# A change to a kernel

A Trainium2 kernel in raw Bass. Each change is traced through the code before it is run; then its result is given, and at the end why.

## The inputs

From the reference program:

~~~python
D_MODEL = 1024
BATCH = 1
SEQ = 1024
DEPTH = 1
DEC_BATCH = 1
DEC_SEQ = 512
PAST_LEN = 128
HEAD_DIM = 64
NA_HEADS = 8
WG_HEADS = 8
WG_KV_HEADS = 2
WG_GROUP = WG_HEADS // WG_KV_HEADS
NA_WIDTH = NA_HEADS * HEAD_DIM
WG_WIDTH = WG_HEADS * HEAD_DIM
WG_KV_WIDTH = WG_KV_HEADS * HEAD_DIM
MIX_WIDTH = NA_WIDTH + WG_WIDTH
IN_WIDTH = 3 * NA_WIDTH + WG_WIDTH + 2 * WG_KV_WIDTH
D_FF = -(-8 * D_MODEL // (3 * 256)) * 256
GRID_W = 64
NA_WIN_ROWS = 8
NA_WIN_COLS = 16
N_META = 16
WINDOW = 128
BLOCK = 128
T5_BUCKETS = 32
T5_MAX_DIST = 128
EPS = 1e-6
NEG_INF = -1e30
SPLITS = (NA_WIDTH, 2 * NA_WIDTH, 3 * NA_WIDTH, 3 * NA_WIDTH + WG_WIDTH,
          3 * NA_WIDTH + WG_WIDTH + WG_KV_WIDTH)
kernel_name = "hybrid_na_swa_encoder"
_drawn_inputs = setup_inputs
def setup_inputs(seed: int = 0) -> dict:
    key = jax.random.key(seed)
    ks = jax.random.split(key, 20)
    f32 = jnp.float32
    def nrm(k, shape, scale):
        return jax.random.normal(k, shape, f32) * scale
    def gain(k, shape):
        return 1.0 + 0.02 * jax.random.normal(k, shape, f32)
    return {
        "x_prompt": nrm(ks[0], (BATCH, SEQ, D_MODEL), 1.0),
        "x_sample": nrm(ks[1], (DEC_BATCH, DEC_SEQ, D_MODEL), 1.0),
        "meta_tokens": nrm(ks[2], (N_META, D_MODEL), 1.0),
        "t5_table": nrm(ks[3], (T5_BUCKETS, WG_HEADS), 0.1),
        "norm1_g": gain(ks[4], (DEPTH, D_MODEL)),
        "w_in": nrm(ks[5], (DEPTH, D_MODEL, IN_WIDTH), D_MODEL ** -0.5),
        "qn_a_g": gain(ks[6], (DEPTH, HEAD_DIM)),
        "kn_a_g": gain(ks[7], (DEPTH, HEAD_DIM)),
        "rpb_a": nrm(ks[8], (DEPTH, NA_HEADS, 2 * NA_WIN_ROWS - 1, 2 * NA_WIN_COLS - 1), 0.1),
        "qn_b_g": gain(ks[9], (DEPTH, HEAD_DIM)),
        "kn_b_g": gain(ks[10], (DEPTH, HEAD_DIM)),
        "sink_b": nrm(ks[11], (DEPTH, WG_HEADS), 0.5),
        "outn_a_g": gain(ks[12], (DEPTH, NA_WIDTH)),
        "outn_b_g": gain(ks[13], (DEPTH, WG_WIDTH)),
        "w_out": nrm(ks[14], (DEPTH, MIX_WIDTH, D_MODEL), MIX_WIDTH ** -0.5),
        "norm2_g": gain(ks[15], (DEPTH, D_MODEL)),
        "w_gate": nrm(ks[16], (DEPTH, D_MODEL, D_FF), D_MODEL ** -0.5),
        "w_up": nrm(ks[17], (DEPTH, D_MODEL, D_FF), D_MODEL ** -0.5),
        "w_down": nrm(ks[18], (DEPTH, D_FF, D_MODEL), D_FF ** -0.5),
    }
def setup_inputs(seed=0):
    import zlib
    import numpy as np
    out = dict(_drawn_inputs(seed))
    spreads = {}
    factors = {'qn_a_g': 4.822,
     'kn_a_g': 5.285,
     'qn_b_g': 4.968,
     'kn_b_g': 4.933,
     'sink_b': 8.0,
     'outn_a_g': 15.765,
     'outn_b_g': 15.586,
     'norm2_g': 5.117,
     't5_table': 3.443,
     'rpb_a': 3.094}
    for name, (base, spread) in spreads.items():
        noise = np.random.default_rng([zlib.crc32(name.encode()), seed]).standard_normal(out[name].shape)
        drawn = base * np.exp(spread * noise) if base else spread * noise
        out[name] = __import__('jax').numpy.asarray(drawn.astype(out[name].dtype))
    for name, factor in factors.items():
        out[name] = (out[name] * factor).astype(out[name].dtype)
    return out
~~~

## The kernel

This version passes the check below. Parts that the changes do not touch are left out, as marked.

~~~python
from contextlib import ExitStack
import numpy as np
import concourse.bass as bass
from concourse import mybir
F32 = mybir.dt.float32
F32R = mybir.dt.float32r
ALU = mybir.AluOpType
ACT = mybir.ActivationFunctionType
P = 128
D = 1024
KT = D // P
SEG = 512
NSEG = 3
NA = 8
HD = 64
META = 16
# ... lines 17 to 46 left out
def hybrid_encoder_layer(nc, x_prompt, x_sample, meta_tokens, t5_table, norm1_g, w_in, qn_a_g, kn_a_g,
# ... lines 48 to 53 left out
    def at(name, shape, dtype, offset):
        size = 4
        for s in shape[1:]:
            size *= s
        assert offset % 32 == 0 and BASE + offset + size <= END, (name, offset, size)
        return nc.alloc_sbuf_tensor_at(name, list(shape), dtype, offset=BASE + offset)
    class Region:
        def __init__(self, offset):
            self.offset = offset
        def __call__(self, name, shape, dtype=F32):
            t = at(name, shape, dtype, self.offset)
# ... lines 65 to 70 left out
    ident = r("ident", [P, P])
# ... lines 72 to 83 left out
    qm = r("qm", [P, NSEG, KT, SEG])
    qm_at = [small + g * KT * SEG * 4 for g in range(NSEG)]
    spare = at("spare", [P, SLOTS, 2 * SEG], F32, r.offset)
# ... lines 87 to 113 left out
    raw = [s(f"raw{i}", [P, SEG + META]) for i in range(2)]
# ... lines 115 to 133 left out
    sq_kv = at("sq_kv", [P, SEG], F32, s.offset)
# ... lines 135 to 145 left out
    rt_kv = at("rt_kv", [P, SEG], F32, s.offset)
    rinv_q = s("rinv_q", [P, 2 * SEG])
    assert BASE + s.offset <= END
    s = Region(qm_at[2] + KT * SEG * 4)
    woh, wol = s("woh", [P, KT, D], F32R), s("wol", [P, KT, D], F32R)
    msh = [s(f"msh{i}", [P, KT, P], F32R) for i in range(2)]
    msl = [s(f"msl{i}", [P, KT, P], F32R) for i in range(2)]
    assert v_at + 3 * 10240 <= s.offset and s.offset + 2 * D * 4 <= v_at + 4 * 10240
    wo_early = [at(f"wo_early{k}", [P, D], F32, (early_at if k < 2 else s.offset) + k % 2 * D * 4)
                for k in range(4)]
# ... lines 156 to 161 stand in the diff
    y_at -= y_at % 32
    assert s.offset <= y_at
    y = at("y", [P, 12, D], F32, y_at)
    raw_at = y_at - KT * 2 * P * 4
    assert s.offset <= raw_at
    graw = at("graw", [P, KT, 2 * P], F32, raw_at)
    s = Region(qm_at[2] + KT * SEG * 4)
    mvh, mvl = s("mvh", [P, 7, 4, 2 * P], F32R), s("mvl", [P, 7, 4, 2 * P], F32R)
    sth, stl = s("sth", [P, 7, 4, P], F32R), s("stl", [P, 7, 4, P], F32R)
    draw0, dh0, dl0 = s("draw0", [P, D]), s("dh0", [P, D], F32R), s("dl0", [P, D], F32R)
    dl1_at = s.offset
    dl1 = s("dl1", [P, D], F32R)
    sum4 = s("sum4", [P, 4, P])
    assert s.offset <= raw_at
    s = Region(y_at + 4 * D * 4)
    uraw = s("uraw", [P, KT, 2 * P])
    t_at = s.offset
    act_f = s("act_f", [P, 2, SEG])
    acth, actl = s("acth", [P, 2, SEG], F32R), s("actl", [P, 2, SEG], F32R)
    e1, u2, u5 = (s(n, [P, 2 * P]) for n in ("e1", "u2", "u5"))
# ... lines 182 to 188 stand in the diff
    table_a = nc.dram_tensor("table_a", [2, 3, NA, P, WIN], F32, kind="Internal").ap()
    table_b = nc.dram_tensor("table_b", [3, NA, P, KEYS], F32, kind="Internal").ap()
    y_dram = nc.dram_tensor("y_dram", [8, P, D], F32, kind="Internal").ap()
    rt_dram = nc.dram_tensor("rt_dram", [16, 16, P], F32, kind="Internal").ap()
    ht_dram = nc.dram_tensor("ht_dram", [P, KT, SEG], F32, kind="Internal").ap()
    with ExitStack() as ctx:
        bank = [ctx.enter_context(nc.psum_tensor(f"bank{i}", [P, 512], F32)) for i in range(8)]
        def sem(name):
            return ctx.enter_context(nc.semaphore(name))
# ... lines 198 to 289 left out
        mix_add = sem("mix_add")
# ... lines 291 to 293 left out
        turned2_out = sem("turned2_out")
# ... lines 295 to 297 left out
        turned2 = sem("turned2")
# ... lines 299 to 306 left out
        act_lo = sem("act_lo")
        y_add = sem("y_add")
        y_spilled = [sem(f"y_spilled{i}") for i in range(4)]
        y_again = [sem(f"y_again{t}") for t in range(4)]
        stored = [sem(f"stored{t}") for t in range(4)]
        s_done = sem("s_done")
# ... lines 313 to 319 left out
        prod = sem("prod")
# ... lines 321 to 323 left out
        def wait(eng, s, v):
            if not isinstance(v, int) or v > 0:
                eng.wait_ge(s, v)
        def waits_apart(eng, *waits):
            for s, v in waits:
                wait(eng, s, v)
# ... lines 330 to 341 left out
        for i, name in enumerate(order):
# ... lines 343 to 365 left out
        def turn_banks(g):
            return (bank[6], bank[7]) if g == 0 else (bank[2], bank[3])
# ... lines 368 to 381 left out
        def units(g, kind, slot):
            if g == 0 and kind != "q":
                return [(0, SEG // 2, bank[slot], bank[4 + slot]),
                        (SEG // 2, SEG // 2 + META, bank[2 + slot], bank[5])]
            return [(0, SEG, bank[slot], bank[4 + slot])]
# ... lines 387 to 392 left out
        def v_turns(g, kind):
            v = raw[1]
            if kind == "kvb" or g == 2:
                return [(v[:, t * P:(t + 1) * P], P, bank[6], t * P) for t in range(4)]
            return [(v[:, t * 64:(t + 1) * 64], 64, bank[6 + t // 4], (t % 4) * P) for t in range(8)]
        def v_dests(g, kind, i):
            c = 8 if kind == "kvb" else i * 2
            out = []
            if kind == "kvb":
                t0 = 0 if g == 2 else 4 * g
                parts = [(bank[6], 0, P, t0)]
            elif g == 2:
                parts = [(bank[6], 0, P, 0)]
            else:
                parts = [(bank[6 + j], 64 * g, 64, 4 * j) for j in range(2)]
# ... lines 408 to 439 left out
        class Head:
# ... lines 441 to 461 left out
            def q_parts(self):
                out = []
                for j, g in enumerate(SEGS[self.seq]):
# ... lines 465 to 496 left out
            def o_bank(self, half):
                return bank[self.o_banks + half]
            def o_parts(self, half, part):
# ... lines 500 to 504 left out
                for j, g in enumerate(SEGS[self.seq]):
# ... lines 506 to 511 left out
            def scale_parts(self):
                out = []
                for j, g in enumerate(SEGS[self.seq]):
# ... lines 515 to 548 left out
        PASS = NF // 2
        LAST = NSEG * PASS
        def cycles(eng, body):
            for g in range(NSEG):
# ... lines 553 to 557 left out
        X, Y, Z, W = (bank[i][:, 0:2 * P] for i in (0, 1, 2, 3))
        SLOT_BANK = (X, Y, Z, X, W, Z, W)
        SLOT_FRESH = (0, 1, 2, 4, 5)
        A21_OR_S2, S1 = (bank[i][:, :].rearrange("p (k c) -> p k c", c=P) for i in (7, 6))
        S_NEEDED = {1: 4, 2: 3, 4: 2, 5: 4}
        ST_POOL = (0, 3, 4, 5, 6)
        T_NEEDED = {1: 4, 2: 4, 4: 6, 6: 8}
        def quarters(raw):
            return {(i, j): raw[:, 4 * j:4 * j + 4, P * i:P * i + P] for i in range(2) for j in range(2)}
        def standing(raw, i):
            a = quarters(raw)
# ... lines 569 to 571 left out
        def moving(g, i):
            t1, t2, t3, t4 = (t[:, :, :] for t in tsum[g])
# ... lines 574 to 577 left out
        DOWN_BANK = (bank[4], bank[5])
        def down_tiles(g, q):
            if q == PASS - 1 and g == NSEG - 1:
# ... lines 581 to 584 left out
        def _(sp):
# ... lines 586 to 614 left out
            def lay_out_a0(c):
                R, W = GEO["prompt"]
# ... lines 617 to 646 left out
            with nc.allow_non_contiguous_dma("bias rows of 31 and per-head gains"):
                sp.dma_start(ident[:, :], c_ident).then_inc(ident_in, 16)
# ... lines 649 to 651 left out
                for j, g_ in enumerate((qn_a_g, kn_a_g, qn_b_g, kn_b_g)):
# ... lines 653 to 657 left out
                for j, g_ in enumerate((outn_a_g, outn_b_g)):
# ... lines 659 to 673 left out
                for q, seq in enumerate(("prompt", "sample")):
                    R, W = GEO[seq]
# ... lines 676 to 700 left out
            def bias_load(h):
                H = Head(h)
                head = H.p * 2 + H.hh
                if H.group == "A":
                    if h % 16 == 0:
                        sp.wait_ge(table_a_out[h // 16], 16 * H.cols)
                    else:
                        wait(sp, bias_ready, max(H.rows_free, h // 16 * 16))
# ... lines 709 to 735 left out
            def lay_out_a1(c):
                R, W = GEO["sample"]
# ... lines 738 to 789 left out
            def ffn_load(raw, cols, s_in, c):
                sp.dma_start(raw[:, :, :], cols[:, :, bass.ds(c * 2 * P, 2 * P)]).then_inc(s_in, 16)
# ... lines 792 to 804 left out
            def ffn_cycle(c, g, q):
                last = q == PASS - 1 and g == NSEG - 1
                column = 0 if q == PASS - 1 else c - PASS * g + 1
                if not last:
                    sp.wait_ge(st_lo_pool, c * 10 + 5)
                    ffn_load(graw, gate_cols, gate_in, column)
# ... lines 811 to 816 left out
                if not last:
                    sp.wait_ge(st_lo_pool, c * 10 + 10)
                    ffn_load(uraw, up_cols, up_in, column)
                if q == 0 and g == 0:
                    sp.wait_ge(turned2, 24)
                    for i in (2, 3):
                        sp.wait_ge(y_spilled[i], 32)
# ... lines 824 to 836 left out
            ffn_load(graw, gate_cols, gate_in, 0)
            for t in range(4, 12):
                sp.wait_ge(mix_add, 2 * t + 2)
                sp.dma_start(y_dram[t - 4], y[:, t, :]).then_inc(y_spilled[(t - 4) // 2], 16)
                if t == 7:
                    sp.wait_ge(y_spilled[0], 32)
                    sp.wait_ge(xn2_done, 6)
                    ffn_load(uraw, up_cols, up_in, 0)
            cycles(sp, ffn_cycle)
            store_y(NSEG - 1)
            for t in range(4):
                sp.wait_ge(stored[t], 16 * NSEG)
        @blk.gpsimd
        def _(pool):
# ... lines 851 to 897 left out
            def meta_values(h):
                H = Head(h)
                wait(pool, o_done, H.bd_free // GROUP)
                for j, src in enumerate((vmh, vml)):
# ... lines 902 to 916 left out
            def keep_meta(g):
                pool.wait_ge(expd, GROUP * g + GROUP)
                wait(pool, m_turned, g - 1)
# ... lines 920 to 922 left out
            def attention(seq):
# ... lines 924 to 933 left out
                for h in range(first, end):
# ... lines 935 to 946 left out
                    if first < h < end - ahead:
                        pool.wait_ge(bias_ready, h + ahead + 1)
                        wait(pool, meta_kept, H.first // GROUP + 1 if H.nt > GROUP else 0)
# ... lines 950 to 978 left out
            def standing_low(n, raw, i):
                pool.wait_ge(st_hi, n * 7 + i + 1)
                pool.tensor_tensor(stl[:, i, :, :], standing(raw, i), f32(sth[:, i, :, :]), ALU.subtract
                                   ).then_inc(st_lo_pool, 1)
# ... lines 983 to 985 left out
                    pool.tensor_tensor(dl[j][:, :], draw[j][:, :], f32(dh[j][:, :]), ALU.subtract).then_inc(down_lo, 1)
            def ffn_cycle(c, g, q):
                if q != 0 or g:
                    down_low(c - 1)
                for i in ST_POOL:
                    standing_low(c * 2 + 1, uraw, i)
                if q != PASS - 1 or g != NSEG - 1:
                    for i in ST_POOL:
# ... lines 994 to 1000 stand in the diff
        @blk.scalar
        def _(act):
            def norm_root(m, rows, x):
                wait(act, ss_done, m)
                act.activation(junk1[0:rows], x, ACT.Square, accum_out=ssq[0:rows, m:m + 1]).then_inc(ss_done, 1)
                act.wait_ge(ss_done, m + 1)
                act.activation(rms[0:rows, m:m + 1], ssq[0:rows, m:m + 1], ACT.Sqrt, bias=eps[0:rows, :],
                               scale=1.0 / D).then_inc(rms_done, 1)
            def norm():
                tiles = norm_tiles()
                def evac(m, rows, c0):
                    for b in range(2):
                        act.wait_ge(turned, 2 * m + b + 1)
                        src = bank[2 * (m % 2) + b][:, 0:4 * rows].rearrange("p (k c) -> p k c", c=rows)
# ... lines 1015 to 1040 left out
            def take_out(g, H):
# ... lines 1042 to 1049 left out
                elif g:
                    act.wait_ge(*((normed, 13 * g) if slot == 0 else (v_turned, 5 * g)))
                if is_normed(H):
                    sq = squares(g, kind)[0]
                    for u0, w, b, _ in us:
                        act.activation(raw[slot][:, u0:u0 + w], b[:, 0:w], ACT.Copy)
# ... lines 1056 to 1060 left out
                for j, (_, _, b, _) in enumerate(us):
                    src, dst = b[:, 0:n], raw[1][:, j * n:(j + 1) * n]
                    if kind == "kv":
                        W, rows = (16 if g == 2 else 8), n // GRID
                        src = src.rearrange("p (r t c) -> p t r c", r=rows, c=W)
                        dst = raw[1][:, 0:SEG].rearrange("p (t r c) -> p t r c", r=8, c=W)
# ... lines 1067 to 1074 left out
            def root(g, H):
# ... lines 1076 to 1078 left out
                if kind == "q":
                    if H >= 2:
                        act.wait_ge(normed, normed_of(g, H - 2))
                    elif g:
                        wait(act, k_lo, 5 * g)
                else:
                    wait(act, k_lo, value_of(g, H) - 1)
# ... lines 1086 to 1089 left out
            def value_high(g, H):
# ... lines 1091 to 1094 left out
                if g == 0:
                    op = act.activation(vmh[:, (value_of(g, H) - 1) * P:value_of(g, H) * P], bank[5][:, 0:P],
# ... lines 1097 to 1123 left out
            def project(g):
                for H in range(18):
# ... lines 1126 to 1134 left out
                    elif g == 1:
# ... lines 1136 to 1146 left out
                    elif H >= 2 and half_step(H - 2)[0] != "q" and slot == 0:
                        key_high(g, H - 2)
                    elif g == 1 and H == 0:
# ... lines 1150 to 1166 left out
            def raise_p(n):
# ... lines 1168 to 1170 left out
                wait(act, pv_done, n // 2 - RING + 1)
                act.activation(turned_to(pth, n), bank[2 + n % 2][:, 0:k * P].rearrange("p (k c) -> p k c", c=P),
                               ACT.Copy).then_inc(p_hi, 1)
            def raise_meta(g):
                act.wait_ge(m_turned, g + 1)
                act.wait_ge(p_turned, min(GROUP * g + 6, 128 if g < 32 else 192))
                wait(act, o_done, g - 1)
                act.activation(pmhl[0:64, g % 2, :], bank[3][0:64, WIN:WIN + P], ACT.Copy).then_inc(m_hi, 1)
# ... lines 1179 to 1194 left out
            def attention(seq):
# ... lines 1196 to 1198 left out
                for n in range(n0, n1 + 8):
# ... lines 1200 to 1207 left out
                    if pair is not None:
# ... lines 1209 to 1211 left out
                        wait(act, rt_stored, 16 * pair)
                        act.activation(rt_sb[0:rows, :], bank[2][0:rows, WIN:WIN + P], ACT.Copy
# ... lines 1214 to 1249 left out
            def group_root(i, slot, first=False):
                act.wait_ge(o_ss, i * 2 + slot + 1)
                if not first:
                    act.wait_ge(mix_add, (i - 1) * 4 + slot * 2 + 2)
                act.activation(group_rms[slot][:, :], bank[6][:, 0:2], ACT.Sqrt, bias=eps[:, :], scale=2.0 / D
# ... lines 1255 to 1258 left out
            def mix_ss(i, slot, first=False):
                tile_ = i * 2 + slot
                act.wait_ge(mix_add, i * 4 + slot * 2 + 2)
                if not first:
                    act.wait_ge(y_root, tile_)
                act.activation(junk2[:, :], y[:, bass.ds(tile_, 1), :].rearrange("p o c -> p (o c)"), ACT.Square,
                               accum_out=ssq[:, bass.ds(tile_, 1)]).then_inc(y_ss, 1)
                act.wait_ge(y_ss, tile_ + 1)
                act.activation(rms[:, bass.ds(tile_, 1)], ssq[:, bass.ds(tile_, 1)], ACT.Sqrt, bias=eps[:, :],
                               scale=1.0 / D).then_inc(y_root, 1)
            def mix_out(i, slot):
                for b in range(2):
                    act.wait_ge(turned2, i * 4 + slot * 2 + b + 1)
                    act.activation(mix_tile(i, slot)[:, 4 * b:4 * b + 4, :],
                                   bank[4 + b][:, :].rearrange("p (k c) -> p k c", c=P), ACT.Copy
                                   ).then_inc(turned2_out, 1)
# ... lines 1275 to 1283 left out
            for slot in range(2):
                mix_split(1, slot)
                mix_group(1, slot)
                mix_ss(0, slot, slot == 0)
            act.wait_ge(o_scaled, 16)
            with act.Fori(2, 5) as i:
                for slot in range(2):
                    mix_split(i, slot)
                    mix_group(i, slot)
                    mix_ss(i - 1, slot)
                    mix_out(i - 2, slot)
            for slot in range(2):
                mix_split(5, slot)
                if slot == 0:
                    mix_group(5, 0)
                else:
                    group_square(5, 1)
                mix_ss(4, slot)
                mix_out(3, slot)
            group_root(5, 1)
            def standing_high(n, raw, i):
                if i in S_NEEDED:
                    act.wait_ge(s_done, n * 4 + S_NEEDED[i])
                wait(act, prod, n * 7 + i - 6)
                act.activation(sth[:, i, :, :], standing(raw, i), ACT.Copy).then_inc(st_hi, 1)
            def moving_high(g, i):
                if i in T_NEEDED:
                    act.wait_ge(t_done, 8 * g + T_NEEDED[i])
                wait(act, prod, 14 * PASS * g + i - 6)
                act.activation(mvh[:, i, :, :], moving(g, i), ACT.Copy).then_inc(mv_hi, 1)
            def block21(n, raw, s_in, c):
                act.wait_ge(s_in, (c + 1) * 16)
                wait(act, st_lo_dve, n * 2)
                act.activation(A21_OR_S2, quarters(raw)[1, 0], ACT.Copy).then_inc(a21_out, 1)
            def down_high(c):
                act.wait_ge(down_in, (c + 1) * 32)
                wait(act, down_mm, c * 8)
                for j in range(2):
                    act.activation(dh[j][:, :], draw[j][:, :], ACT.Copy).then_inc(down_hi, 1)
            def first_product(n):
                act.wait_ge(prod, n * 7 + 1)
                wait(act, comb, n * 5 - 4)
                act.activation(e1[:, :], X, ACT.Copy).then_inc(e_done, 1)
            def silu(at_, src, s, v):
                act.wait_ge(s, v)
                act.activation(hidden(*at_), src, ACT.Silu).then_inc(silu_done, 1)
            def act_high(c):
                wait(act, down_mm, c * 8)
                for j in range(2):
                    act.wait_ge(m_done, c * 4 + 3 + j)
                    act.activation(acth[:, j, :], act_f[:, j, :], ACT.Copy).then_inc(act_hi, 1)
            def ffn_cycle(c, g, q):
                gate_n, up_n = c * 2, c * 2 + 1
                last = q == PASS - 1 and g == NSEG - 1
                def up_high(i):
                    standing_high(up_n, uraw, i)
                def gate_high(i):
                    if not last:
                        standing_high(c * 2 + 2, graw, i)
                    if q == PASS - 1 and not last:
                        moving_high(g + 1, i)
                if q != 0 or g:
                    block21(up_n, uraw, up_in, c)
# ... lines 1347 to 1356 stand in the diff
                    silu(at_, hidden(*at_), comb, gate_n * 5 + 3 + i)
                if last:
                    down_high(c)
                else:
                    block21(c * 2 + 2, graw, gate_in, c + 1)
# ... lines 1362 to 1385 stand in the diff
        @blk.vector
        def _(dve):
            dve.memset(eps[:, :], EPS).then_inc(eps_ready, 1)
            dve.memset(ones[:, :], 1.0)
            dve.memset(kmeta[:, :, META:MK].bitcast(F32), 0.0)
            def line_sums():
                dve.wait_ge(const_in, 16 * 13)
                for j in (0, 2):
                    dve.tensor_scalar(gains[:, j:j + 1], gains[:, j:j + 1], SCALE, None, ALU.mult)
                for k, c0 in enumerate(range(0, LEN_T5, 512)):
                    n = min(512, LEN_T5 - c0)
                    dve.wait_ge(line_mm, k + 1)
                    op = dve.tensor_tensor(line_b[:, c0:c0 + n], bank[5 + k][0:NA, 0:n], band[:, c0:c0 + n], ALU.add)
# ... lines 1399 to 1405 left out
            def norm():
                tiles = norm_tiles()
                def evac(m, rows, c0):
                    for b in range(2):
                        dve.wait_ge(turned_hi, 2 * m + b + 1)
                        src = bank[2 * (m % 2) + b][:, 0:4 * rows].rearrange("p (k c) -> p k c", c=rows)
# ... lines 1412 to 1421 left out
            def first_queries(seq):
                first = HEADS_OF[seq][0]
                for i, q in enumerate(qs[seq]):
# ... lines 1425 to 1430 left out
            def divide(g, H):
                kind, i, slot = half_step(H)
                raw_, rt = raw[slot], squares(g, kind)[1][slot]
# ... lines 1434 to 1448 left out
            def value_low(g, H):
# ... lines 1450 to 1454 left out
                if g == 0:
                    op = dve.tensor_tensor(vml[:, (v - 1) * P:v * P], bank[5][:, 0:P],
# ... lines 1457 to 1473 left out
            def project(g):
                for H in range(18):
# ... lines 1476 to 1481 left out
                    elif g == 1:
# ... lines 1483 to 1488 left out
                    elif H >= 2 and half_step(H - 2)[0] != "q" and H % 2 == 0:
                        key_low(g, H - 2)
                    elif g == 1 and H == 0:
# ... lines 1492 to 1502 left out
            def last_keys(g, k):
# ... lines 1504 to 1512 left out
                op = dve.scalar_tensor_tensor(out=rt_kv[:, c], in0=raw[0][:, c], scalar=gains[:, 3:4],
# ... lines 1514 to 1522 left out
            def highest(n):
# ... lines 1524 to 1528 left out
                if n % GROUP == 0:
                    wait(dve, p_turned, n - GROUP)
                    wait(dve, meta_kept, n // GROUP - 1)
                dve.wait_ge(scored, n + 1)
                dve.tensor_tensor_reduce(logit[:, n % (2 * GROUP), 0:w], bank[n % 2][:, 0:w], H.bias_of(t),
                                         -1.0, 3e38, ALU.add, ALU.min, negm[:, h % 2, t:t + 1]).then_inc(maxed, 1)
            def lower_p(n):
# ... lines 1536 to 1538 left out
                dve.tensor_tensor(turned_to(ptl, n), bank[2 + n % 2][:, 0:k * P].rearrange("p (k c) -> p k c", c=P),
                                  f32(turned_to(pth, n)), ALU.subtract).then_inc(p_lo, 1)
            def keep_meta(g):
                dve.wait_ge(expd, GROUP * g + GROUP)
                wait(dve, m_turned, g - 1)
# ... lines 1544 to 1546 left out
            def lower_meta(g):
# ... lines 1548 to 1550 left out
                dve.tensor_tensor(pm[64:P, :], bank[3][0:64, WIN:WIN + P], f32(pm[0:64, :]), ALU.subtract
# ... lines 1552 to 1558 left out
            def attention(seq):
# ... lines 1560 to 1570 left out
                for n in range(n0, n1 + 9):
# ... lines 1572 to 1586 left out
                    if n0 <= n - 2 < n1:
                        lower_p(n - 2)
                        h, t = where(n - 2)
                        if t == Head(h).nt - 1:
                            dve.wait_ge(expd, n - 1)
                            wait(dve, rt_turned, h // 2)
# ... lines 1593 to 1604 left out
                        sample_low(k)
            norm()
            for g in (0, 1):
                project(g)
            attention("prompt")
            project(2)
            attention("sample")
            for k in range(KT):
# ... lines 1613 to 1627 stand in the diff
                dve.wait_ge(o_sq, i * 2 + slot + 1)
                dve.tensor_reduce(osum[slot][:, :, :], osq[:, :, :].rearrange("p (g k) c -> p g c k", g=2),
                                  mybir.AxisListType.X, ALU.add).then_inc(o_sum, 1)
            def group_inverses(i, slot):
                dve.wait_ge(o_root, i * 2 + slot + 1)
                dve.reciprocal(group_rms[slot][:, :], group_rms[slot][:, :]).then_inc(o_inv, 1)
                dve.wait_ge(o_inv, i * 2 + slot + 1)
            def mix_adds(i, slot, half):
# ... lines 1636 to 1638 left out
                for group in range(2):
                    if group:
                        dve.wait_ge(mix_part, i * 4 + slot * 2 + half + 1)
                    op = dve.scalar_tensor_tensor(
                        out=yt, in0=bank[2 * half + group][:, :],
                        scalar=group_rms[slot][:, group:group + 1], in1=yt, op0=ALU.mult, op1=ALU.add)
                    op.then_inc(mix_add if group else mix_part, 1)
            def mixed(i, before):
                for slot in range(2):
# ... lines 1648 to 1651 left out
                        dve.wait_ge(g2_in, 16)
                    for half in range(2):
                        mix_adds(i, slot, half)
                    if before is not None:
                        normed2(before, slot, isinstance(before, int))
            mixed(0, None)
            mixed(1, 0)
            for part in (1, 2):
# ... lines 1660 to 1675 stand in the diff
                                  ).then_inc(st_lo_dve, 1)
            def token_sum(g, n):
                i, piece = n // 2, slice(n % 2 * 2, n % 2 * 2 + 2)
                t = [t_[:, piece, :] for t_ in tsum[g]]
                if i in (1, 3):
                    dve.wait_ge(t_done, 8 * g + n - 1)
                a = quarter(g, *((0, 1), (1, 1), (1, 1), (1, 0))[i])[:, piece, :]
                b = (quarter(g, 0, 0)[:, piece, :], t[0], quarter(g, 0, 1)[:, piece, :], t[1])[i]
                dve.tensor_tensor(t[i], a, b, ALU.subtract).then_inc(t_done, 1)
            def moving_low(g, i):
                dve.wait_ge(mv_hi, 7 * g + i + 1)
                dve.tensor_tensor(mvl[:, i, :, :], moving(g, i), f32(mvh[:, i, :, :]), ALU.subtract
                                  ).then_inc(mv_lo, 1)
            def first_sums(n):
                dve.wait_ge(prod, n * 7 + 2)
                dve.wait_ge(e_done, n + 1)
                dve.tensor_tensor(u2[:, :], Y, e1[:, :], ALU.add).then_inc(comb, 1)
                dve.wait_ge(prod, n * 7 + 3)
                dve.wait_ge(comb, n * 5 + 1)
                dve.tensor_tensor(u5[:, :], Z, u2[:, :], ALU.add).then_inc(comb, 1)
            def last_sum(n, i, dst):
                dve.wait_ge(prod, n * 7 + 5 + i)
                dve.wait_ge(comb, n * 5 + 2)
                dve.tensor_tensor(dst, (W, Z, W)[i], (u5, u5, u2)[i][:, :], ALU.add).then_inc(comb, 1)
            def times(c, n, i):
                if i < 0:
                    dve.wait_ge(prod, n * 7 + 4)
# ... lines 1703 to 1706 left out
                dve.tensor_tensor(a_, X if i < 0 else (Y, Z, W)[i], a_, ALU.mult).then_inc(m_done, 1)
            def act_low(c, j):
                dve.wait_ge(act_hi, c * 2 + j + 1)
                dve.tensor_tensor(actl[:, j, :], act_f[:, j, :], f32(acth[:, j, :]), ALU.subtract).then_inc(act_lo, 1)
# ... lines 1711 to 1716 left out
                    dve.tensor_tensor(yt, DOWN_BANK[half][:, :], yt, ALU.add).then_inc(y_add, 1)
                    if then is not None:
                        then(2 * t + half)
            def ffn_cycle(c, g, q):
                first = q == 0 and g == 0
                last = q == PASS - 1 and g == NSEG - 1
                gate_n, up_n = c * 2, c * 2 + 1
                turn = q == PASS - 1 and not last
# ... lines 1725 to 1751 stand in the diff
                if not last:
                    weight_sums(c * 2 + 2, graw)
                first_sums(up_n)
                if not last:
                    standing_low(c * 2 + 2, graw, 1)
# ... lines 1757 to 1803 stand in the diff
                act_low(LAST - 1, j)
            for t in range(4):
                add_down(LAST - 1, NSEG - 1, None, t)
        @blk.tensor
        def _(pe):
            pe.wait_ge(ident_in, 16)
            def line_products():
                pe.wait_ge(const_in, 16 * 13)
                pe.wait_ge(t5_in, 16 * 3)
                for k, c0 in enumerate(range(0, LEN_T5, 512)):
                    n = min(512, LEN_T5 - c0)
                    pe.matmul(bank[5 + k][0:NA, 0:n], t5_sb[:, :], bucket[:, c0:c0 + n], start=True, stop=True
                              ).then_inc(line_mm, 1)
            def norm():
                for m, rows, _, _ in norm_tiles():
                    pe.wait_ge(xn_done, m + 1)
                    for b in range(2):
                        wait(pe, turned_lo, 2 * (m - 2) + b + 1)
                        for k in range(4):
                            c = (4 * b + k) * P
                            op = pe.transpose(bank[2 * (m % 2) + b][:, k * rows:(k + 1) * rows],
                                              xt[m % 3][0:rows, c:c + P], ident[0:rows, 0:rows])
# ... lines 1826 to 1828 left out
            def x_turn(n):
                g = n // 4
                pe.wait_ge(xn_done, 5 + n + 1)
                for b in range(2):
                    wait(pe, staged, 2 * n - 1 + b if n % 4 else 0)
                    for k in range(4):
                        op = pe.transpose(turn_banks(g)[b][:, k * P:(k + 1) * P],
                                          xs[n % 2][:, b, k * P:(k + 1) * P], ident[:, :])
# ... lines 1837 to 1861 left out
            def after(g, H):
                kind, i, slot = half_step(H)
                v = v_number(g, kind, i)
                if is_normed(H):
# ... lines 1866 to 1869 left out
                    wait(pe, root_done, j - 1 if kind == "q" and H else j)
                    if H == 0:
                        wait(pe, v_lo, 5 * g)
                    if g == 0 and kind != "q":
                        wait(pe, v_lo, v)
# ... lines 1875 to 1881 left out
                wait(pe, v_lo, v)
                if g == 0 and H == 9:
                    pe.wait_ge(staged, 8)
                for src, rows, b, c0 in v_turns(g, kind):
                    op = pe.transpose(b[0:rows, c0:c0 + P], src, ident[:, :])
                if g == 0:
                    pe.wait_ge(root_done, normed_number(g, kind, 0, i) + 1)
                    op = pe.transpose(bank[5][:, 0:P], vtm[:, :], ident[:, :])
                op.then_inc(v_turned, 1)
            def project(g):
                for H in range(18):
# ... lines 1893 to 1895 left out
                    elif g == 1:
# ... lines 1897 to 1901 left out
            def scores(n):
# ... lines 1903 to 1912 left out
                wait(pe, maxed, n - 1)
                S = bank[n % 2]
# ... lines 1915 to 1920 left out
            def turn(n, c):
                return pe.transpose(bank[2 + n % 2][:, c * P:(c + 1) * P],
                                    logit[:, n % (2 * GROUP), MK + c * P:MK + (c + 1) * P], ident[:, :])
            def turn_meta(g):
                pe.wait_ge(meta_kept, g + 1)
                pe.transpose(bank[3][0:64, WIN:WIN + P], pmeta[:, g % 2, :], ident[:, :]).then_inc(m_turned, 1)
            def turn_sums(pair):
                nt = Head(2 * pair).nt
                pe.wait_ge(inv_done, 2 * pair + 2)
                pe.transpose(bank[2][0:2 * nt, WIN:WIN + P], rinv[:, 0:2 * nt], ident[:, :]).then_inc(rt_turned, 1)
# ... lines 1931 to 1951 left out
            def attention(seq):
                n0, n1 = TILES[seq]
                pe.wait_ge(q_zero, 1 if seq == "prompt" else 2)
                for n in range(n0 - 1, n1 + 5):
# ... lines 1956 to 1964 left out
                    if summed:
# ... lines 1966 to 1971 left out
                        if fresh:
                            wait(pe, o_out, max(2 * duo // GROUP - 3, n0 // GROUP))
                    pair = pair_beside(m, seq)
                    beside = m % GROUP == 1 and n0 <= m - 5 < n1
                    for i in range(3):
                        if summed and i < 2:
                            op = values(duo, t + side, i, fresh and i == 0)
                        if i == 0 and (chunks or beside or pair is not None):
                            wait(pe, p_lo, min(m - 1, n1))
# ... lines 1981 to 1986 left out
                        if i < chunks:
                            turned = turn(m, i)
# ... lines 1989 to 2005 left out
            def mix(i, first, before, last=False):
                for slot in range(2):
                    if before is not None:
                        turn2(before, slot, isinstance(before, int) and before == 0 and slot == 0)
# ... lines 2010 to 2012 left out
                    for half in range(2):
                        c = slice(half * 512, half * 512 + 512)
                        if not (first and slot == 0):
                            pe.wait_ge(mix_add, i * 4 + slot * 2 + half - 1)
                        for k in range(KT):
                            if first and slot == 0 and half == 0:
                                pe.wait_ge(wo_lo, k + 1)
                            op = product(pe, bank[2 * half + k // 4][:, :],
# ... lines 2021 to 2023 left out
                        if half == 0:
                            pe.wait_ge(o_sum, i * 2 + slot + 1)
                            if not (first and slot == 0):
                                pe.wait_ge(o_root, i * 2 + slot)
                            for group in range(2):
                                op = pe.matmul(bank[6][:, group:group + 1], osum[slot][:, group, :],
                                               ones[:, 0:1], start=(group == 0), stop=True,
                                               skip_group_check=True)
# ... lines 2032 to 2045 stand in the diff
            mix(2, False, 0)
            with pe.Fori(3, 5) as i:
                mix(i, False, i - 2)
            mix(5, False, 3, True)
# ... lines 2050 to 2059 stand in the diff
                        pe.wait_ge(st_lo_pool, n * 5 + ST_POOL.index(i) + 1)
                    else:
                        pe.wait_ge(st_lo_dve, n * 2 + i)
                    if i in (0, 1, 2, 4) and gate:
                        wait(pe, m_done, c * 4 - 4 + (1, 2, 3, 0, 4)[i])
                    elif i == 0:
                        pe.wait_ge(silu_done, c * 4 + 1)
                    elif i in (1, 2, 4):
                        pe.wait_ge(comb, n * 5 - 5 + (0, 1, 4, 0, 5)[i])
                    elif i == 3:
# ... lines 2070 to 2075 left out
                    op.then_inc(prod, 1)
            def down(c, tiles, first=False):
                pe.wait_ge(down_lo, c * 2 + 2)
                pe.wait_ge(act_lo, c * 2 + 2)
# ... lines 2080 to 2087 left out
                                         (dh[j][:, col], dl[j][:, col]), j == 0, j == 1)
                        op.then_inc(down_mm, 1)
            def ffn_cycle(c, g, q):
                first = q == 0 and g == 0
                seven_products(c * 2, c, g, q, True)
                tiles = down_tiles(g, q)
                start = g == 0 and q == 1
                if not first and len(tiles[0]):
# ... lines 2096 to 2102 stand in the diff
            cycles(pe, ffn_cycle)
            down(LAST - 1, range(4))
def shape_constants():
    ident = np.eye(P, dtype=np.float32)
    head = np.arange(P) // HD
    head_mean = (head[:, None] == head[None, :]).astype(np.float32) / np.float32(HD)
    row, tile_ = np.arange(P)[:, None], np.arange(GROUP)[None, :]
    block = np.concatenate([row % 64 // META == tile_, row // META == tile_], 1).astype(np.float32)
    mask = np.full((2, P, 3, WIN), MASKED, np.float32)
    for q, seq in enumerate(("prompt", "sample")):
        R, W = GEO[seq]
# ... lines 2114 to 2134 left out
    return {"c_ident": ident, "c_head_mean": head_mean, "c_block": block, "c_mask_a": mask,
# ... lines 2136 to 2139 left out
def kernel(**inputs):
# ... lines 2141 to 2150 left out
    for i, shape in enumerate(_OUTS):
# ... lines 2152 to 2155 left out
~~~

## The check

Each version is built for the chip and then run in the instruction-level simulator with its race detector on. The run must end, and the outputs must be finite and agree with the reference within bounds. A version can fail by a data race, a semaphore race, a deadlock, NaN or inf, wrong values, a read of memory that it has not written, or a refusal by the build. The simulator fills memory that was never written with NaN and refuses most reads of bytes that still belong to an earlier tile.

## Change 1, to the kernel above

~~~diff
--- before.py
+++ after.py
@@ -156,6 +156,7 @@
     xn = [s(f"xn{i}", [P, D]) for i in range(2)]
     g2 = s("g2", [P, D])
     junk2 = s("junk2", [P, D])
+    last_xn = [xn[1], junk2]
     osq = s("osq", [P, KT, P])
     osum = [s(f"osum{i}", [P, 2, P]) for i in range(2)]
     y_at = END - BASE - 12 * D * 4
@@ -182,7 +183,7 @@
     draw = [draw0, s("draw1", [P, D])]
     dh, dl = [dh0, s("dh1", [P, D], F32R)], [dl0, dl1]
     assert BASE + s.offset <= END
-    tsum = [[at(f"tsum0{i}", [P, 4, 2 * P], F32, a) for i, a in enumerate((dl1_at, t_at, t_at + 4096, t_at + 8192))]]
+    tsum = [[at(f"tsum0{i}", [P, 4, 2 * P], F32, a) for i, a in enumerate((t_at, t_at + 4096, dl1_at, t_at + 8192))]]
     tsum += [[at(f"tsum1{i}", [P, 4, 2 * P], F32, qm_at[0] + i * 4096) for i in range(4)]] * 2
     line_a_dram = nc.dram_tensor("line_a_dram", [6, NA, LEN_A], F32, kind="Internal").ap()
     line_b_dram = nc.dram_tensor("line_b_dram", [3, NA, LEN_B], F32, kind="Internal").ap()
@@ -994,7 +995,7 @@
                         standing_low(c * 2 + 2, graw, i)
             for i in ST_POOL:
                 if i == 5:
-                    pool.wait_ge(turned2, 22)
+                    pool.wait_ge(turned2, 18)
                 standing_low(0, graw, i)
             cycles(pool, ffn_cycle)
             down_low(LAST - 1)
@@ -1347,10 +1348,16 @@
                     act_high(c - 1)
                     down_high(c - 1)
                     first_product(gate_n)
-                for i in range(3):
-                    up_high(i)
-                wait(act, act_lo, c * 2)
-                silu((0, 0), X, prod, gate_n * 7 + 4)
+                if q == 0 and g == 0:
+                    up_high(0)
+                    silu((0, 0), X, prod, gate_n * 7 + 4)
+                    up_high(1)
+                    up_high(2)
+                else:
+                    for i in range(3):
+                        up_high(i)
+                    wait(act, act_lo, c * 2)
+                    silu((0, 0), X, prod, gate_n * 7 + 4)
                 for i in range(3, 7):
                     up_high(i)
                 for i, at_ in enumerate(ORDER):
@@ -1362,24 +1369,27 @@
                 first_product(up_n)
                 for i in range(7):
                     gate_high(i)
-                if q == 0 and g == 0:
-                    mix_out(5, 1)
+                    if q == 0 and g == 0 and i >= 5:
+                        mix_out(5, i - 5)
             block21(0, graw, gate_in, 0)
             mix_ss(5, 0)
             mix_out(4, 0)
             act.wait_ge(mix_mm, 24)
             for i in range(7):
+                if i == 0:
+                    standing_high(0, graw, 0)
+                    moving_high(0, 0)
+                    mix_out(4, 1)
+                    continue
                 moving_high(0, i)
                 standing_high(0, graw, i)
-                if i == 0:
-                    mix_out(4, 1)
-                elif i == 2:
+                if i == 2:
                     act.wait_ge(y_spilled[2], 32)
                     first_product(0)
                 elif i == 3:
                     block21(1, uraw, up_in, 0)
-            mix_ss(5, 1)
-            mix_out(5, 0)
+                elif i == 4:
+                    mix_ss(5, 1)
             act.activation(ssq[:, 0:1], eps[:, :], ACT.Silu)
             cycles(act, ffn_cycle)
             act_high(LAST - 1)
@@ -1613,15 +1623,17 @@
                 dve.wait_ge(wo_hi, k + 1)
                 dve.scalar_tensor_tensor(out=wol[:, k, :], in0=wo_raw(k), scalar=out_gain[:, k:k + 1],
                                          in1=f32(woh[:, k, :]), op0=ALU.mult, op1=ALU.subtract).then_inc(wo_lo, 1)
-            def normed2(i, slot, first):
+            def normed2(i, slot, first, last=False):
                 tile_ = i * 2 + slot
                 dve.wait_ge(y_root, tile_ + 1)
                 r_ = rms[:, bass.ds(tile_, 1)]
                 dve.reciprocal(r_, r_).then_inc(y_inv, 1)
                 dve.wait_ge(y_inv, tile_ + 1)
-                if not first:
+                if last:
+                    dve.wait_ge(turned2, 20)
+                elif not first:
                     dve.wait_ge(turned2, tile_ * 2 - 2)
-                dve.scalar_tensor_tensor(out=xn[slot][:, :],
+                dve.scalar_tensor_tensor(out=(last_xn if last else xn)[slot][:, :],
                                          in0=y[:, bass.ds(tile_, 1), :].rearrange("p o c -> p (o c)"),
                                          scalar=r_, in1=g2[:, :], op0=ALU.mult, op1=ALU.mult).then_inc(xn2_done, 1)
             def group_sums(i, slot):
@@ -1660,16 +1672,21 @@
                 dve.wait_ge(y_in[part], 16)
             with dve.Fori(2, 5) as i:
                 mixed(i, i - 1)
-            def weight_sums(n, raw):
+            def bank_sums(n, raw):
                 a = quarters(raw)
                 dve.wait_ge(a21_out, n + 1)
                 dve.tensor_tensor(S1, A21_OR_S2, a[1, 1], ALU.add).then_inc(s_done, 1)
                 dve.tensor_tensor(a[1, 0], a[0, 0], A21_OR_S2, ALU.subtract).then_inc(s_done, 1)
                 dve.wait_ge(s_done, n * 4 + 2)
                 dve.tensor_tensor(A21_OR_S2, S1, a[0, 0], ALU.subtract).then_inc(s_done, 1)
+            def fourth_sum(n, raw):
+                a = quarters(raw)
                 wait(dve, st_lo_pool, n * 5)
                 dve.wait_ge(s_done, n * 4 + 3)
                 dve.tensor_tensor(sum4[:, :, :], a[0, 1], A21_OR_S2, ALU.subtract).then_inc(s_done, 1)
+            def weight_sums(n, raw):
+                bank_sums(n, raw)
+                fourth_sum(n, raw)
             def standing_low(n, raw, i):
                 dve.wait_ge(st_hi, n * 7 + i + 1)
                 dve.tensor_tensor(stl[:, i, :, :], standing(raw, i), f32(sth[:, i, :, :]), ALU.subtract
@@ -1725,27 +1742,27 @@
                 def tokens_low(i):
                     if turn:
                         moving_low(g + 1, i)
-                if q == 0 and g == 1:
-                    dve.wait_ge(turned2_out, 24)
+                if q == 1 and g < 2:
+                    dve.wait_ge(turned2_out, 16 + 8 * g)
                 def tokens_sum(n):
-                    if q in (0, 1) and g < NSEG - 1 and n < 4:
-                        token_sum(g + 1, 4 * q + n)
+                    if q == 1 and g < NSEG - 1:
+                        token_sum(g + 1, n)
                 tiles = down_tiles(g, q)
                 if not first:
                     act_low(c - 1, 0)
                     act_low(c - 1, 1)
-                weight_sums(up_n, uraw)
                 if not first:
+                    weight_sums(up_n, uraw)
                     first_sums(gate_n)
                 standing_low(up_n, uraw, 1)
-                standing_low(up_n, uraw, 2)
+                if not first:
+                    standing_low(up_n, uraw, 2)
                 for i in range(3):
                     last_sum(gate_n, i, hidden(*ORDER[i]))
+                    if first and i == 1:
+                        standing_low(up_n, uraw, 2)
                 if first:
-                    normed2(5, 1, False)
-                    dve.wait_ge(turned2_out, 16)
-                    for n in range(4):
-                        tokens_sum(n)
+                    fourth_sum(up_n, uraw)
                 else:
                     for t in tiles[0]:
                         add_down(c - 1, g, q, t, tokens_sum)
@@ -1757,47 +1774,51 @@
                 tokens_low(0)
                 if not last:
                     standing_low(c * 2 + 2, graw, 2)
+                if first:
+                    for slot in range(2):
+                        normed2(5, slot, False, True)
                 times(c, up_n, -1)
                 for i in range(3):
                     last_sum(up_n, i, (Y, Z, W)[i])
                     times(c, up_n, i)
-                    if i < 2:
-                        tokens_low(1 + i)
-                tokens_low(3)
+                    if i == 0:
+                        tokens_low(1)
                 if not first:
                     for t in tiles[1]:
                         add_down(c - 1, g, q, t, tokens_sum)
-                        if t < 3:
-                            tokens_low(4 + t)
+                        tokens_low(2 + t)
+                    if turn:
+                        tokens_low(6)
             group_sums(5, 0)
             group_inverses(5, 0)
+            dve.wait_ge(turned2_out, 8)
+            dve.wait_ge(y_spilled[1], 32)
+            for n in range(4):
+                token_sum(0, n)
             for half in range(2):
                 mix_adds(5, 0, half)
             normed2(4, 0, False)
             group_sums(5, 1)
             normed2(4, 1, False)
-            dve.wait_ge(turned2_out, 8)
-            dve.wait_ge(y_spilled[1], 32)
-            for n in range(4):
-                token_sum(0, n)
+            token_sum(0, 4)
+            token_sum(0, 5)
             group_inverses(5, 1)
             mix_adds(5, 1, 0)
             weight_sums(0, graw)
-            normed2(5, 0, False)
-            token_sum(0, 4)
-            token_sum(0, 5)
+            moving_low(0, 0)
             mix_adds(5, 1, 1)
-            moving_low(0, 0)
             standing_low(0, graw, 1)
             moving_low(0, 1)
             standing_low(0, graw, 2)
             moving_low(0, 2)
+            moving_low(0, 3)
             dve.wait_ge(y_spilled[2], 32)
             token_sum(0, 6)
             token_sum(0, 7)
-            moving_low(0, 3)
             first_sums(0)
-            for i in range(4, 7):
+            moving_low(0, 4)
+            bank_sums(1, uraw)
+            for i in range(5, 7):
                 moving_low(0, i)
             cycles(dve, ffn_cycle)
             for j in range(2):
@@ -2032,14 +2053,14 @@
                             op.then_inc(o_ss, 1)
                             if last and slot == 1:
                                 turn2(4, 0)
-            def turn2(i, slot, first=False):
+            def turn2(i, slot, first=False, last=False):
                 pe.wait_ge(xn2_done, i * 2 + slot + 1)
                 for b in range(2):
                     if not first:
                         pe.wait_ge(turned2_out, i * 4 + slot * 2 + b - 1)
                     for k in range(4):
                         c = (4 * b + k) * P
-                        op = pe.transpose(bank[4 + b][:, k * P:(k + 1) * P], xn[slot][:, c:c + P], ident[:, :])
+                        op = pe.transpose(bank[4 + b][:, k * P:(k + 1) * P], (last_xn if last else xn)[slot][:, c:c + P], ident[:, :])
                     op.then_inc(turned2, 1)
             mix(0, True, None)
             mix(1, False, None)
@@ -2050,10 +2071,10 @@
             turn2(4, 1)
             def seven_products(n, c, g, q, gate):
                 for i in range(7):
-                    if i == 0 and gate and q == 0 and g == 0:
-                        pe.wait_ge(mix_add, 24)
-                    if i == 2 and gate and q == 0 and g == 0:
-                        turn2(5, 0)
+                    if i in (0, 2) and gate and q == 0 and g == 0:
+                        pe.wait_ge(mix_add, 23 + i // 2)
+                    if i == 6 and not gate and q == 0 and g == 0:
+                        turn2(5, 0, last=True)
                     if gate and q == 0:
                         pe.wait_ge(mv_lo, 7 * g + i + 1)
                     if i in ST_POOL:
@@ -2096,7 +2117,7 @@
                     down(c - 1, tiles[0], start)
                 seven_products(c * 2 + 1, c, g, q, False)
                 if first:
-                    turn2(5, 1)
+                    turn2(5, 1, last=True)
                     pe.wait_ge(turned2_out, 24)
                 elif len(tiles[1]):
                     down(c - 1, tiles[1], start and not len(tiles[0]))
~~~

### Trace

1. Hunks in order.
 - `last_xn = [xn[1], junk2]`: a list, no space.
 - `tsum[0]`: piece 0 moves from `dl1_at` to `t_at`, piece 1 to `t_at+4096`, piece 2 to `dl1_at`.
 - Pool: the wait before `standing_low(0, graw, 5)` drops from `turned2` 22 to 18.
 - Act: first-cycle silu order, `mix_out(5, ...)` moved into the `gate_high` loop, prologue reordered, `mix_ss(5,1)` earlier.
 - DVE: `normed2(last)`, `weight_sums` split, token sums moved to q == 1, prologue reordered.
 - PE: `turn2(last)`, `mix_add` waits 23 and 24, `turn2(5,0)` moved to i == 6 of the up products.

2. Counts of `turned2`. Each `turn2` adds 2, so tile t (i*2+slot) brings it to 2t+2: tile 8 gives 18, tile 9 gives 20, tile 10 gives 22, tile 11 gives 24. `turned2_out` follows from `mix_out`, with an offset: tile 4 is `mix(2, False, 0)`'s i=0, so the index runs over tiles 0 to 11 and totals 24.

3. `last_xn`. Tile 10 is written into `xn[1]`, last read by `turn2(4, 1)` (tile 9), complete at `turned2` 20. `if last: dve.wait_ge(turned2, 20)` closes it. Tile 11 goes to `junk2`, which Act writes as Square output in `mix_ss`; the last is `mix_ss(5,1)`, whose root increments `y_root` to 12. `dve.wait_ge(y_root, tile_ + 1)` for tile 11 asks 12, and the root waits `y_ss` 12, so the junk2 write is done. The addresses of xn and junk2 versus the FFN buffers matter now, since junk2 lives longer: `s` starts at `qm_at[2] + KT*SEG*4`, and `mvh, mvl, sth, stl, draw0...` start at the same place.

4. Offsets relative to that base B.
 - Early region: woh 32768, wol 32768 (65536); msh 2×4096 and msl 2×4096 (81920).
 - If nothing hidden intervenes, xn0 starts at 81920. The hunk shows xn as the first line, and `wo_early` allocates at explicit offsets. So xn0 81920, xn1 86016, g2 90112, junk2 94208 to 98304, osq 98304 to 102400, osum 2×1024 to 104448.
 - FFN: mvh 7×4×256×4 = 28672, mvl to 57344; sth 7×4×128×4 = 14336 to 71680; stl to 86016; draw0 86016 to 90112; dh0 90112 to 94208; dl0 94208 to 98304; dl1 98304 to 102400; sum4 to 104448.
 - Thus xn1 = draw0, g2 = dh0, junk2 = dl0, osq = dl1, osum = sum4; xn0 covers the tail of stl (i=5,6), 71680+5×2048 = 81920.

5. Pool wait 18: `standing_low(0, graw, 5)` writes stl[5] at 81920 to 83968, which is xn0. Last xn0 reader is now tile 8 (tile 10 moved to xn1), complete at `turned2` 18. Consistent. stl[6] follows on the same queue, covered by that wait too.

6. draw0 is loaded by SP. Tile 10 in `xn[1]` is read until `turned2` 22 and junk2 until 24. Printed SP code at q == 0, g == 0: `sp.wait_ge(turned2, 24)` precedes the left-out loads. dh0 (g2) is written by Act in `down_high(0)`, after `down_in`; dl0 by Pool after `down_hi`. Both stand behind turned2 24.

7. tsum[0] placement: pieces 0 (t_at = act_f 4096), 1 (acth 4096), 2 (dl1 = osq), 3 (actl). Which tiles of y lie there? The region is `y_at + 4*D*4`, tiles 4 on: uraw 8192 bytes = tiles 4, 5; act_f = tile 6, acth = tile 7, actl = tile 8. `token_sum(0, n)` n=0..3 writes t[0], t[1]: tiles 6, 7. `y_spilled[1]` covers tiles 6, 7 at 32, waited. Act reads tiles 6, 7 only in earlier `mix_ss`; `normed2` reads of them precede on DVE's queue, with the `o_inv` wait of `group_inverses(5, 0)` between. Does spilling after `mix_add` prove `mix_ss` read tile 7? `y_root` for tile 7 was waited by DVE's `normed2`, earlier. Good.
 n=4,5 write piece 2 (dl1 = osq): osq is written for group (5,1) and read by `group_sums(5, 1)` on DVE, issued before `token_sum(0, 4)`. A read then write on DVE, ordered by the `y_inv` wait of `normed2(4,1)` between them; osq's Act writer was met by `o_sq`. n=6,7 write tile 8 after `y_spilled[2]` 32; tile 8 and its `normed2(4,0)` are earlier.

8. Which quarter sources do these sums read? n=0..3 need quarters (0,1), (1,1), (0,0) of the first token segment: `dve.wait_ge(turned2_out, 8)` covers tiles 0 to 3, segment 0. For i = 1, 3, `wait t_done 8*g+n-1`: n=2 asks 1, n=3 asks 2, n=6 asks 5, n=7 asks 6. In-order, met.

9. Segment 1 sums at q == 1, g == 0: `turned2_out` 16; tsum1 at `qm_at[0]`, which may hold segment 0's token tiles. Previously they began in the first cycle. Trips: q=1, g=0: `add_down` over tiles[0] and tiles[1] calls `then(2*t+half)`, n=0..7, one call for all 8 if tiles cover four t's. `token_sum(1, n)` then runs n = 0..7 once. For g=1, q=1: tsum[2] is the same buffer, wait `turned2_out` 24, and `t_done` is to reach 24. The last reader of tsum[1], `moving_low(1, ...)` and `moving_high(1, ...)`, falls at the turn of g=0; Act's readers are ordered by `mv_hi`, waited in `moving_low`. Does qm_at[0] conflict with quarter sources? The location of segment 0's transposed tokens is left out, but the same buffer was written in the first cycle before; later is not earlier.

10. `tokens_low` at turn: 0; 1 at i == 0; then 2+t for t = 0..3 gives 2..5, provided tiles[1] has four entries; then 6. If tiles[1] were fewer, indices would be missing, yet `down_tiles` is only partly printed. The old code used `4 + t` for `t < 3` and thus needed t = 0, 1, 2 in tiles[1]; the new one needs t = 3 as well. The printed special case tests `q == PASS - 1 and g == NSEG - 1`, excluded by `turn`. For n = 0..7 in q 0 and 1 of the old code (4*q+n, n<4), tiles[0] at q=1 supplied the t=0,1 calls at least. With q=1, the total over both halves is four tiles under any split. At q = PASS-1 four in tiles[1] remains unseen.

11. Act prologue: i=0 issues `standing_high(0)` then `moving_high(0,0)`, formerly the reverse; sth and mvh overlay woh/wol/msh (57344 to 71680 and 0 to 28672), guarded by `act.wait_ge(mix_mm, 24)`. `moving_high(0, i)` needs `t_done` 4 at i=1, 6 at i=4, 8 at i=6. `standing_high` i=1 needs `s_done` 4 from `weight_sums(0)`, issued after `mix_adds(5,1,0)`.
 `mix_out(4,1)` needs `turned2` 20; PE's `turn2(4,1)` waits `xn2_done` 10 from `normed2(4,1)`. Then i=2: `first_product(0)` needs `prod` 1, i.e. PE's product 0: `mix_add` 23, `mv_lo` 1, `st_lo_pool` 1.

12. Does that circle? DVE: `mix_adds(5,1,0)` (23), `weight_sums(0)` needs `a21_out` 1 (Act `block21(0)`, early), `moving_low(0,0)`, `mix_adds(5,1,1)` (24), `standing_low(0,1)`, `moving_low(0,1)`, ..., `moving_low(0,3)` needs Act's `moving_high` 3. Act reaches i=3 after `first_product(0)`, which waits `y_spilled[2]` and `prod` 1: both free. Then DVE waits `y_spilled[2]`, sums 6, 7, `first_sums(0)` (needs prod 2 and 3: PE waits `mix_add` 24 at i=2, ST lows 1, 2, `mv_lo` 3). Act i=4: moving_high needs t_done 6, met; `standing_high(0,4)` needs s_done 2; then `mix_ss(5,1)` needs `mix_add` 24; i=6 needs t_done 8. `moving_low(0,4)` then `bank_sums(1, uraw)` needs `a21_out` 2, Act i=3's `block21(1)`, with `wait(st_lo_dve, 2)`: DVE's two earlier `standing_low`. No circle.

13. `bank_sums(1)` overwrites S1 and A21_OR_S2 (banks 6, 7) and `a[1,0]` of uraw. Readers of S1/S2 of product set 0 are standing highs/lows on Act, Pool and DVE. Act's `block21(1)` at i=3 writes bank 7 while gate standings 4..6 remain: do any read the banks? `S_NEEDED` {1:4, 2:3, 4:2, 5:4}: 1 needs sum4, 2 needs S2, 4 needs a[1,0], 5 sum4. S1 (bank 6) seems unused by standings save perhaps unmapped; S_NEEDED has no 1 value, and Pool handles 0,3,4,5,6, which cannot read PSUM. So only 1 and 2 use banks or sum4 via DVE. Item 5 needing 4 on Pool is sum4. Thus bank users finished at `st_lo_dve` 2. Bank 6 was also used by `group_rms` sums, read by Act's `group_root(5,1)` before `o_root`, met by `group_inverses(5,1)`.

14. sum4 of the gate: `fourth_sum(1)` waits `st_lo_pool` 5. In the first cycle it comes after the last sums. But Act issues `up_high(0)`, silu, `up_high(1)` needing `s_done` 8, whose DVE supply is `fourth_sum`. DVE first cycle: `standing_low(up_n, uraw, 1)` is issued before `fourth_sum`. It waits `st_hi` 1*7+2 = 9, i.e. Act's `standing_high(1, uraw, 1)`, which asks `s_done` n*4 + S_NEEDED[1] = 4+4 = 8. 15. Count `s_done` at that point. `weight_sums(0)` gives 4; `bank_sums(1, uraw)` has three increments, giving 7. The eighth is only in `fourth_sum(1, uraw)`, which in the first cycle stands under `if first: fourth_sum(up_n, uraw)`, after `standing_low(up_n, uraw, 1)` and the three `last_sum`s. The first cycle skips `weight_sums(up_n, uraw)`. Every printed `s_done` increment is in these two functions, and the hunk shows the whole DVE stretch from cycle start to `fourth_sum`.

 Could Act's wait be less than 8? `if i in S_NEEDED: act.wait_ge(s_done, n * 4 + S_NEEDED[i])` with `S_NEEDED = {1: 4, ...}` and n = 1: exactly 8, and neither line is altered. Is `st_hi` 9 reachable without it? Seven come from the prologue, the eighth from `up_high(0)`, the ninth from `up_high(1)` itself. Act therefore waits for 8 and DVE waits for 9, each held by the other. Vector and Scalar queues are strict FIFO per the Trainium skill's TensorE page, so `fourth_sum` cannot pass the blocked wait.

16. Old order: `weight_sums(up_n, uraw)` wholly preceded `standing_low(up_n, uraw, 1)`, so 8 was reached. Remaining PE places: product 6 of the up set carries `turn2(5, 0, last=True)`, after the blockage; Act's `mix_out(5, 0)` at gate i = 5 too. Neither is reached.

17. Weighing: the buffer aliasing in steps 3 to 7 is guarded by printed waits, and step 10's unseen split comes much later. The DVE/Act cycle in the first FFN cycle depends on no timing and is expected on every schedule, so the run is forecast to stop in deadlock.

Verdict before the run: it deadlocks (chance of passing: 4 in 100).

### Result

The version deadlocked.

~~~text
DeadlockException: Deadlock detected!
simulate(): machine quiescent with 42 timeline(s) still parked — deadlock:
  core 0 I-15391: parked on SemWait { wait: SyncWait { sync_type: semaphore, id: 252, ant_name: Some("comb"), wait_mode: sem_ge_imm, wait_value: Some(3), wait_reg: None }, receive_overhead_ns: 29 }
  core 0 I-1817: parked on SemWait { wait: SyncWait { sync_type: semaphore, id: 244, ant_name: Some("st_hi"), wait_mode: sem_ge_imm, wait_value: Some(11), wait_reg: None }, receive_overhead_ns: 35 }
~~~

## Trying a fix

Steps 14 and 15 found it. `st_hi` 11 fits Pool's `standing_low(1, uraw, 3)`, held by Act at the missing eighth `s_done`; `comb` 3 is likely PE's left-out wait before gate product 6, held by DVE's first `last_sum`. `fourth_sum` must precede DVE's `st_hi` 9 wait.

~~~diff
--- before.py
+++ after.py
@@ -1755,4 +1755,6 @@
                     weight_sums(up_n, uraw)
                     first_sums(gate_n)
+                if first:
+                    fourth_sum(up_n, uraw)
                 standing_low(up_n, uraw, 1)
                 if not first:
@@ -1762,7 +1764,5 @@
                     if first and i == 1:
                         standing_low(up_n, uraw, 2)
-                if first:
-                    fourth_sum(up_n, uraw)
-                else:
+                if not first:
                     for t in tiles[0]:
                         add_down(c - 1, g, q, t, tokens_sum)
~~~

`fourth_sum(1, uraw)` waits only for `st_lo_pool` 5 and `s_done` 7, both supplied by the prologue, so it brings `s_done` to 8 and Act can raise `st_hi` to 9. The Pool count also protects the old `sum4`. No increment is added or lost. The remaining risk is a race that the early stop hid, in the moved token sums or the late `turn2(5, ...)`; their printed waits look complete. Chance of passing: 86 in 100.

The patched version passed the check.

The run confirms that `s_done` 8 now comes before Vector's `st_hi` wait, and that the moved token sums and late transposes pass in the simulator; the patched version was not run on a chip. It cures the fault. It gives up the change's late `fourth_sum` in the first cycle, but keeps the early `bank_sums`. Act's wait in `standing_high` is another place, if the left-out `standing` shows that item 1 needs no `sum4`, and only where Act cannot then read bank 7 while `fourth_sum` reads it on Vector. The reading of `comb` 3 guessed at a left-out line.

## Why change 1 failed

The rule that decides the case: an engine with a strict FIFO queue cannot reach an increment that stands behind a wait which only that increment can release. The queues of Vector and Scalar are such queues by a skill page; the two counts come from the code. Before the change the whole `weight_sums(up_n, uraw)` stood ahead of `standing_low(up_n, uraw, 1)`. A chip would hang too (not run).

The trace in hindsight. The forecast before the run was right. Steps 14 and 15 decided it, and their counts hold when recounted. Step 2 is false in "tile 4 is `mix(2, False, 0)`'s i=0": that call turns `before` = 0, which is tiles 0 and 1. Step 13's "1 needs sum4", "2 needs S2" and "Item 5 needing 4 on Pool is sum4" are guesses, since `standing` is left out, and so is "S1 (bank 6) seems unused by standings". Its list of readers of S1 and S2 wrongly includes Pool, which cannot read PSUM, as the step itself says later. Step 10's claim that `tiles[0]` at q=1 supplied the calls for t = 0 and 1 is also unsupported, since `tiles[1]` could have supplied them. Steps 6 and 10 rested on left-out loads and on `down_tiles`. The patched version keeps the buffer moves, the 18 and 20 waits and the token sums, and passes, so those doubts are settled for the simulator only.

To carry over. When a change splits a function that increments a semaphore and delays one part, recount every absolute wait on that semaphore, and check that the delayed increment does not stand behind a wait that can be released, directly or through other engines, only after that increment.
